# A change to a kernel

A Trainium2 kernel in raw Bass. Each change is traced through the code before it is run; then its result is given, and at the end why.

## The inputs

From the reference program:

~~~python
D_MODEL = 1024
BATCH = 1
SEQ = 128
DEPTH = 1
DEC_BATCH = 1
DEC_SEQ = 256
PAST_LEN = 128
GRID_W = 64
EPS = 1e-6
N_MOD = 6
A_HEADS = 8
A_HEAD_DIM = 64
A_V_DIM = 2 * A_HEAD_DIM
A_QK_W = A_HEADS * 2 * A_HEAD_DIM
A_V_W = A_HEADS * A_V_DIM
Q_BLOCK = 128
ROPE_BASE = 10000.0
S_INNER = 2 * D_MODEL
S_HEADDIM = 64
S_HEADS = S_INNER // S_HEADDIM
S_GROUPS = 4
S_HPG = S_HEADS // S_GROUPS
S_STATE = 128
S_CONV = 3
S_CHUNK = 128
S_CONV_CH = S_INNER + 2 * S_GROUPS * S_STATE
N_EXPERTS = 16
EC_FACTOR = 2
D_FF = 2 * D_MODEL
IN_SIZES = (A_QK_W, A_QK_W, A_V_W, S_INNER, S_CONV_CH, 2 * S_HEADS, 2 * D_MODEL)
IN_SPLIT = tuple(sum(IN_SIZES[:i + 1]) for i in range(len(IN_SIZES) - 1))
IN_WIDTH = sum(IN_SIZES)
kernel_name = 'hybrid_diffattn_ssd_ec_diffusion_step'
~~~

The reference program's inputs, by name, type and shape:

~~~text
x_prompt: float32 [1, 128, 1024]
x_sample: float32 [1, 256, 1024]
cache_k: float32 [1, 1, 128, 8, 128]
cache_v: float32 [1, 1, 128, 8, 128]
state_ssd: float32 [1, 1, 2, 32, 64, 128]
c: float32 [1, 1024]
c_ctx: float32 [1024]
w_ada: float32 [1, 1024, 6144]
b_ada: float32 [1, 6144]
g_pre_mix: float32 [1, 1024]
g_post_mix: float32 [1, 1024]
g_pre_ffn: float32 [1, 1024]
g_post_ffn: float32 [1, 1024]
w_in: float32 [1, 1024, 10304]
lam_q1: float32 [1, 64]
lam_k1: float32 [1, 64]
lam_q2: float32 [1, 64]
lam_k2: float32 [1, 64]
w_subln: float32 [1, 128]
conv_w: float32 [1, 3, 3072]
conv_b: float32 [1, 3072]
dt_bias: float32 [1, 2, 32]
a_log: float32 [1, 2, 32]
d_skip: float32 [1, 32]
w_ssd_norm: float32 [1, 2048]
w_o_attn: float32 [1, 1024, 1024]
w_o_ssd: float32 [1, 2048, 1024]
w_out: float32 [1, 1024, 1024]
w_router: float32 [1, 1024, 16]
w_gate: float32 [1, 16, 1024, 2048]
w_up: float32 [1, 16, 1024, 2048]
w_down: float32 [1, 16, 2048, 1024]
~~~

## The kernel

This version passes the check below. Parts that the changes do not touch are left out, as marked.

~~~python
import math
from contextlib import ExitStack
import numpy as np
import concourse.bass as bass
from concourse import mybir
F32 = mybir.dt.float32
U32 = mybir.dt.uint32
ALU = mybir.AluOpType
ACT = mybir.ActivationFunctionType
AX = mybir.AxisListType
P = 128
NT = 3
NTOK = NT * P
D = 1024
KT = D // P
EPS = 1e-6
CW = 512
A_HEADS, A_HD, A_VD = 8, 64, 128
S_INNER, S_HEADS, S_HD, S_GROUPS, S_STATE = 2048, 32, 64, 4, 128
S_HPG = S_HEADS // S_GROUPS
# ... lines 21 to 24 left out
LAM_INIT = 0.8 - 0.6 * math.exp(-0.3 * 0)
Q0, K0, V0 = 0, 1024, 2048
Z0, X0, B0, C0 = 3072, 5120, 7168, 7680
DT0, GA0, GS0 = 8192, 8256, 9280
# ... lines 29 to 37 stand in the diff
    todo += [("w_in", GS0 + j * CW, 0) for j in range(2)]
    todo += [("w_o_ssd", j * CW, k) for j in range(2) for k in range(2)]
# ... lines 40 to 42 left out
    return todo
MIXER_CHUNKS = mixer_chunks()
# ... lines 45 to 50 stand in the diff
        mixer[n] = by_partition(np.asarray(inputs[name])[0, k * D:(k + 1) * D, c:c + CW])
    gate, up, down = (np.asarray(inputs[n])[0] for n in ("w_gate", "w_up", "w_down"))
# ... lines 53 to 62 left out
def shape_constants():
# ... lines 64 to 68 left out
    half, nf = A_HD // 2, A_HD // 4
# ... lines 70 to 78 left out
    axis = (i % A_HD) // half
    ang = pos[axis] * inv[i % nf][:, None]
    c[:, C_COS:C_COS + 2 * P] = np.cos(ang.astype(np.float32))
# ... lines 82 to 89 stand in the diff
        self.eng, self.sem, self.n = eng, sem, 0
# ... lines 91 to 95 left out
def build(nc, t_in, t_out, consts, scratch):
    ctx = ExitStack()
    with ctx:
# ... lines 99 to 101 left out
        def sem(name):
            if name not in sems:
                sems[name] = ctx.enter_context(nc.semaphore(name))
            return sems[name]
        def at(kib, *shape):
            n = int(np.prod(shape))
            off = int(kib * 256)
            assert off + n <= 53184, (kib, shape)
            v = arena[:, off:off + n]
            if len(shape) == 1:
                return v
            names = "abcd"[:len(shape)]
            return v.rearrange(f"p ({' '.join(names)}) -> p {' '.join(names)}",
                               **{k: s for k, s in zip(names[1:], shape[1:])})
        slots = [at(16 * s, KT, CW) for s in range(FF_SLOTS)]
        cst = at(96, C_END)
        ident, tri_f, tri_b = cst[:, C_ID:C_ID + P], cst[:, C_TF:C_TF + P], cst[:, C_TB:C_TB + P]
# ... lines 119 to 141 stand in the diff
        stat = small(48)
        neg_max, row_max, row_sum, inv_sum = small(2, 2), small(2, 2), small(2, 2), small(2, 2)
# ... lines 144 to 160 stand in the diff
        ytmp = at(84.75, 512)
        junk = at(86.75, 512)
        cbm = at(88.75, 2, 2, P)
        st_out = at(90.75, 2, 512)
        BC = at(134, 8, PAD)
        BTM = at(146.25, NT, 512)
# ... lines 167 to 170 left out
        qT = at(134, A_HEADS, NTOK)
        kT = at(146, A_HEADS, 512)
# ... lines 173 to 182 stand in the diff
        o_sb = at(83, 4, P)
# ... lines 184 to 205 left out
        xeT = at(170, KT, NE, CAP)
# ... lines 207 to 212 stand in the diff
        assert NM % 2 == 0
        AT = {}
# ... lines 215 to 224 left out
        def _(pe):
            n_p, n_x, n_w, n_t = [0], [0], [0], [0]
            AT["chunk_end"] = []
            def p_written():
                pe.wait_ge(sem("p_free"), n_p[0])
            def x_written():
                pe.wait_ge(sem("x_free"), n_x[0])
# ... lines 232 to 235 left out
                    pe.wait_ge(sem("p_free"), n + k - 4)
# ... lines 237 to 239 left out
            def x_bank():
                n = n_x[0]
                n_x[0] += 1
                if n >= 4:
                    pe.wait_ge(sem("x_free"), n - 3)
                return psum[:, 4 + n % 4]
            def x_done(mm):
                mm.then_inc(sem("x_ready"), 1)
# ... lines 248 to 254 stand in the diff
            def cm_tile(w, ct, src=None, last=False):
                src = h1T if src is None else src
# ... lines 257 to 272 left out
            def ada():
                w = chunk()
                b = p_bank()
                for k in range(KT):
                    q = k % 4
                    mm = pe.matmul(b[32 * q:32 * q + 32, :], cond[:, k, :], w[:, k, :], start=k < 4, stop=k >= 4,
                                   tile_position=(0, 32 * q))
                p_done(mm)
                chunk_used()
                ada_at.append(n_p[0])
            def ada_cm(j):
# ... lines 284 to 291 stand in the diff
            AT["ada_x"] = []
            def transposes(pairs):
                b = x_bank()
                at_ = 0
                for src in pairs:
                    rows, width = src.shape[0], int(np.prod(src.shape[1:]))
                    mm = pe.transpose(b[0:width, at_:at_ + rows], src, ident[0:rows, 0:rows])
# ... lines 299 to 318 stand in the diff
                    cm_tile(w, ct, last=ct == 3)
# ... lines 320 to 380 left out
            for u, (g, t) in enumerate(units):
                if t == 0:
# ... lines 383 to 392 stand in the diff
                x_done(mm)
                first, *others = beside(g, t)
                side(first)
                if t == 0:
                    for d in range(2):
# ... lines 398 to 406 stand in the diff
                    for d in range(2):
# ... lines 408 to 424 left out
                x_done(mm)
# ... lines 426 to 436 stand in the diff
            x_written()
# ... lines 438 to 454 left out
            def rope(i):
                pe.wait_ge(sem("p_free"), AT["q"] + i + 1)
# ... lines 457 to 459 left out
            for i in range(2 * A_HEADS):
# ... lines 461 to 463 left out
# ... lines 464 to 477 stand in the diff
                    tm_tile(w, t, last=t == 2)
            AT["v"] = n_p[0]
            pairs = [(h, t) for h in range(A_HEADS) for t in range(NT)]
            NA = len(pairs)
# ... lines 482 to 488 stand in the diff
# ... lines 489 to 524 left out
                    pe.wait_ge(sem("x_free"), aT_at[i - 3])
# ... lines 526 to 554 left out
                pe.wait_ge(sem("x_free"), h2_at[t])
# ... lines 556 to 605 left out
            with pe.Fori(0, NE // GE) as g:
# ... lines 607 to 649 left out
                for n, (t, half) in enumerate([(t, half) for t in range(NT) for half in range(2)]):
# ... lines 651 to 657 left out
# ... lines 658 to 668 stand in the diff
                sp.dma_start(slots[s].rearrange("p k n -> p (k n)"), expert_w[e, c]).then_inc(sem(f"ff_slot{s}"), 16)
            def wait_used(e, c):
                if c >= 8 and c % 2:
                    sp.wait_ge(sem(f"d_ready{(c - 8) // 2}"), e + 1)
                elif c % 2:
                    sp.wait_ge(sem("gu_ready"), e * 4 + (c // 2 + 1))
                else:
                    sp.wait_ge(sem("ff_used"), e * 6 + (c // 2 + 1))
            for c in range(12):
                if c == 0:
                    sp.wait_ge(sem("ssd_over"), 1)
                if c == 2:
                    sp.wait_ge(sem("attn_over"), 1)
                if c == 4:
                    sp.wait_ge(sem("p_ready"), AT["chunk_end"][NM - 1][1])
# ... lines 684 to 690 left out
# ... lines 691 to 703 stand in the diff
                pool.tensor_tensor(out, src, stat[:, 40:41], ALU.pow).then_inc(sem("pow_done"), 1)
            def store(dst, src, waits):
# ... lines 706 to 713 stand in the diff
            def load_cs(n):
                g, t = units[n // 2]
                if n >= 4:
                    pool.wait_ge(sem("x_ready"), AT["y"][n // 2 - 2])
# ... lines 718 to 731 stand in the diff
            def y_power(u):
                power(stat[:, 8 + u % 2:9 + u % 2], stat[:, 10 + u % 2:11 + u % 2], ("yms_ready", u + 1))
            for u, (g, t) in enumerate(units):
# ... lines 735 to 739 left out
                if t == 0:
# ... lines 741 to 757 stand in the diff
            pool.wait_ge(sem("p_ready"), AT["scores"][-1])
            pool.dma_start(x[:, 0, :], t_in["x_prompt"][0]).then_inc(sem("x_again"), 16)
            pool.dma_start(x[:, 1:3, :], t_in["x_sample"][0].rearrange("(t p) d -> p t d", p=P)).then_inc(sem("x_again"), 16)
            pool.wait_ge(sem("attn_over"), 1)
            pool.dma_start(wr, t_in["w_router"][0].rearrange("(k p) n -> p k n", p=P)).then_inc(sem("wr_in"), 16)
# ... lines 763 to 765 left out
            pool.wait_ge(sem("x_ready"), AT["dispatched"])
# ... lines 767 to 775 left out
        def _(act):
# ... lines 777 to 783 left out
            def p_free(ins):
                return ins.then_inc(sem("p_free"), 1)
            def t_write():
# ... lines 787 to 812 stand in the diff
                    act.wait_ge(sem("x_ready"), AT["ada_x"][j - 2])
# ... lines 814 to 819 stand in the diff
# ... lines 820 to 823 left out
                act.wait_ge(sem("p_free"), n_p[0])
                act.activation(cc, r[:, 1:PAD + 1], ACT.Identity, scale=vec_b[:, 24 + ch:25 + ch],
                               bias=vec_b[:, 72 + ch:73 + ch]).then_inc(sem("conv_in"), 1)
# ... lines 827 to 836 left out
                act.wait_ge(sem("p_free"), n)
                t_write()
                act.activation(th, zs2[:, g % 2, t, :], ACT.Tanh).then_inc(sem("t_ready"), 1)
            def items(todo):
                prev = None
                for it in [*todo, None]:
# ... lines 843 to 855 left out
                    if prev:
# ... lines 857 to 865 stand in the diff
            act.wait_ge(sem("dt_abs"), 1)
            act.activation(t_tot, tmp_a, ACT.Exp).then_inc(sem("dt_exp"), 1)
            act.activation(a_neg, a_neg, ACT.Exp).then_inc(sem("a_exp"), 1)
# ... lines 869 to 891 left out
                    act.wait_ge(sem("ssd_over"), 1)
# ... lines 893 to 932 left out
            act.wait_ge(sem("x_free"), AT["oTa"])
# ... lines 934 to 937 left out
                act.wait_ge(sem("p_free"), n_p[0])
                if t == 0:
                    act.wait_ge(sem("attn_over"), 1)
                act.activation(xn[:, t, :], y[:, t, :], ACT.Square, accum_out=stat[:, 32 + t:33 + t]).then_inc(sem("sq_ready"), 1)
                act.wait_ge(sem("xnew_ready"), t + 1)
                act.activation(xn[:, t, :], x[:, t, :], ACT.Square, accum_out=stat[:, 32 + t:33 + t]).then_inc(sem("sq_ready"), 1)
# ... lines 944 to 960 left out
            with act.Fori(0, NE // GE) as g:
                for i in range(GE):
# ... lines 963 to 966 left out
                    for j in range(2):
                        act.wait_ge(sem(f"d_ready{j}"), g * GE + (i + 1))
                        for q in range(2):
                            c0 = j * CW + q * 2 * P
                            for dst, lo in ((stage_s, 0), (stage_p, CAP_S)):
                                cp = act.activation(dst[CAP_S * i:CAP_S * (i + 1), c0:c0 + 2 * P],
                                                    psum[HALF * q + lo:HALF * q + lo + CAP_S, 5 + j, 0:2 * P], ACT.Copy)
                        cp.then_inc(sem(f"d_free{j}"), 1)
            for t in range(NT):
                act.wait_ge(sem("comb_done"), 6 * (NE // GE - 1) + 2 * (t + 2))
                if t:
                    act.wait_ge(sem("sq_ready"), 9 + t)
                act.activation(last_junk, y[:, t, :], ACT.Square,
                               accum_out=stat[:, 32 + t:33 + t]).then_inc(sem("sq_ready"), 1)
        @block.vector
        def _(dve):
            c = Count(dve, sem("dve_step"))
            n_x, n_t, n_c = [0], [0], [0]
            z_at = {}
            def x_take():
                n = n_x[0]
                n_x[0] += 1
                dve.wait_ge(sem("x_ready"), n + 1)
                return psum[:, 4 + n % 4]
            def x_free(ins):
                return ins.then_inc(sem("x_free"), 1)
            def link(ins):
                c.do(ins)
                c.settle()
            def x_settle():
# ... lines 997 to 1050 stand in the diff
            last.then_inc(sem("pads_ready"), 1)
# ... lines 1052 to 1068 left out
            def items(todo):
                prev = None
                for it in [*todo, None]:
# ... lines 1072 to 1080 left out
                        prev[0](*prev[1:])
# ... lines 1082 to 1088 stand in the diff
            dve.tensor_tensor(tmp_a, dt, cs, ALU.min).then_inc(sem("dt_abs"), 1)
            dve.wait_ge(sem("dt_exp"), 1)
            dve.tensor_scalar(cs, t_tot, 1.0, None, ALU.add).then_inc(sem("dt_one"), 1)
# ... lines 1092 to 1116 left out
            dve.wait_ge(sem("x_ready"), n_x[0])
# ... lines 1118 to 1128 left out
            def mean_square(u):
                dve.wait_ge(sem("ysq_ready"), u + 1)
                dve.tensor_scalar(stat[:, 10 + u % 2:11 + u % 2], stat[:, 36 + u % 2:37 + u % 2], 1.0 / 512, EPS,
                                  ALU.mult, ALU.add).then_inc(sem("yms_ready"), 1)
            def rstd_of(u):
                dve.wait_ge(sem("pow_done"), pw[0] + 1)
# ... lines 1135 to 1145 left out
            for u, (g, t) in enumerate(units):
# ... lines 1147 to 1149 left out
                if t == 0:
# ... lines 1151 to 1159 stand in the diff
                    last = dve.tensor_tensor(cbm[:, u % 2, d, :], b[:, 0:P], tri, ALU.mult)
                x_free(last)
                if t < 2:
                    if t == 1:
                        dve.wait_ge(sem("x_ready"), n_x[0])
# ... lines 1165 to 1185 left out
                if t == 0:
                    for d in range(2):
                        b = x_take()
                        if g:
                            dve.wait_ge(sem("stored"), 32 * g)
# ... lines 1191 to 1200 stand in the diff
                if u:
# ... lines 1202 to 1222 left out
            dve.wait_ge(sem("p_free"), AT["gs"])
            x_settle()
            dve.memset(lam_t[:, 6:7], 0.0).then_inc(sem("ssd_over"), 1)
            for i in range(KT):
                dve.wait_ge(sem("p_free"), AT["gs"] + i + 1)
                dve.scalar_tensor_tensor(mergedT[:, i, :], gsT[:, i, :], 1.0, proj_tmp[:, i % 2, :],
                                         ALU.add, ALU.mult).then_inc(sem("merged_ready"), 1)
            for i in range(2 * A_HEADS):
                h = i % A_HEADS
                b = x_take()
                dst = qT[:, h, P:NTOK] if i < A_HEADS else kT[:, h, 2 * P:4 * P]
                c.do(dve.tensor_tensor(dst, rope_raw[:, i % 2, :], cos_t, ALU.mult))
                x_free(dve.tensor_tensor(rope_tmp, b[:, 0:2 * P], sin_t, ALU.mult))
                c.settle()
# ... lines 1237 to 1248 stand in the diff
            for i in range(NA + 5):
# ... lines 1250 to 1258 left out
                    dve.wait_ge(sem("pow_done"), pw[0] + 1)
# ... lines 1260 to 1265 left out
                    dve.wait_ge(sem("p_free"), AT["scores"][j] + 2)
# ... lines 1267 to 1278 left out
                if 3 <= i <= NA + 2:
# ... lines 1280 to 1285 left out
                    dve.tensor_tensor_reduce(out=o_junk, in0=o_sb[:, j % 4, :], in1=o_sb[:, j % 4, :],
                                             scale=1.0 / A_VD, scalar=EPS, op0=ALU.mult, op1=ALU.add,
                                             accum_out=stat[:, 16 + j % 4:17 + j % 4]).then_inc(sem("oms_ready"), 1)
                if i >= 5:
                    j = i - 5
                    h, t = divmod(j, NT)
# ... lines 1292 to 1298 stand in the diff
                dve.wait_ge(sem("p_free"), AT["attn_end"] + i + 1)
                tv = proj_tmp[:, i % 2, :]
                link(dve.scalar_tensor_tensor(tv, gaT[:, i, :], 1.0, tv, ALU.add, ALU.mult))
                dve.tensor_tensor(mergedT[:, i, :], mergedT[:, i, :], tv, ALU.add).then_inc(sem("merged_ready"), 1)
# ... lines 1303 to 1319 left out
            def residual(m, r, signal, done, sq):
                for t in range(NT):
                    dve.wait_ge(sem("sq_ready"), sq + t + 1)
                    dve.tensor_scalar(stat[:, m + t:m + t + 1], stat[:, 32 + t:33 + t], 1.0 / D, EPS, ALU.mult, ALU.add)\
                       .then_inc(sem(signal), 1)
                for t in range(NT):
                    dve.wait_ge(sem("pow_done"), pw[0] + t + 1)
                    link(dve.scalar_tensor_tensor(y[:, t, :], y[:, t, :], stat[:, r + t:r + t + 1],
                                                  Gb[:, min(t, 1), :], ALU.mult, ALU.mult))
                    dve.tensor_tensor(x[:, t, :], x[:, t, :], y[:, t, :], ALU.add).then_inc(sem(done), 1)
                pw[0] += NT
            dve.wait_ge(sem("x_again"), 32)
            def mean_square(dst, src, n, signal):
                dve.wait_ge(sem("sq_ready"), n)
                dve.tensor_scalar(dst, src, 1.0 / D, EPS, ALU.mult, ALU.add).then_inc(sem(signal), 1)
            def tile_norm(t):
                s0 = stat[:, 32 + t:33 + t]
                mean_square(stat[:, 24 + t:25 + t], s0, 3 + 2 * t + 1, "ms2_ready")
                dve.wait_ge(sem("pow_done"), pw[0] + 1)
                link(dve.scalar_tensor_tensor(y[:, t, :], y[:, t, :], stat[:, 20 + t:21 + t],
                                              Gb[:, min(t, 1), :], ALU.mult, ALU.mult))
                dve.tensor_tensor(x[:, t, :], x[:, t, :], y[:, t, :], ALU.add).then_inc(sem("xnew_ready"), 1)
                mean_square(stat[:, 4 + t:5 + t], s0, 3 + 2 * t + 2, "ms3_ready")
                dve.wait_ge(sem("pow_done"), pw[0] + 2)
                dve.tensor_scalar(xn[:, t, :], x[:, t, :], stat[:, t:t + 1], None, ALU.mult).then_inc(sem("xn2_ready"), 1)
                pw[0] += 2
            def tile_to_h2(t):
# ... lines 1347 to 1393 left out
                    dve.wait_ge(sem("x_ready"), n_x[0])
# ... lines 1395 to 1421 left out
            with dve.Fori(0, NE // GE) as g:
# ... lines 1423 to 1440 left out
                for n, (t, half) in enumerate([(t, half) for t in range(NT) for half in range(2)]):
                    dve.wait_ge(sem("comb_ready"), g * 6 + (n + 1))
                    acc = y[:, t, half * CW:(half + 1) * CW]
                    dve.tensor_tensor(acc, acc, psum[:, (7, 4)[n % 2], :], ALU.add).then_inc(sem("comb_done"), 1)
            dve.wait_ge(sem("comb_done"), 2 + 6 * (NE // GE))
            residual(24, 20, "ms4_ready", "out_ready", 9)
    return nc
def kernel(**inputs):
    import numpy as _np
# ... lines 1450 to 1473 stand in the diff
~~~

## The check

Each version is built for the chip and then run in the instruction-level simulator with its race detector on. The run must end, and the outputs must be finite and agree with the reference within bounds. A version can fail by a data race, a semaphore race, a deadlock, NaN or inf, wrong values, a read of memory that it has not written, or a refusal by the build. The simulator fills memory that was never written with NaN and refuses most reads of bytes that still belong to an earlier tile.

## Change 1, to the kernel above

~~~diff
--- before.py
+++ after.py
@@ -29,9 +29,11 @@
 PAD = NTOK + 1
 TOK = (0, P + 1, 2 * P + 1)
 FF_SLOTS = 6
-C_ID, C_TF, C_TB, C_PM, C_ON, C_COS, C_SIN, C_IO, C_SEL, C_END = 0, 128, 256, 384, 512, 640, 896, 1152, 1154, 1156
+C_ID, C_TF, C_TB, C_PM, C_ON, C_COS, C_SIN, C_IO, C_END = 0, 128, 256, 384, 512, 640, 896, 1152, 1154
+ADA_ORDER = (0, 2, 1, 3, 4, 5, 6, 7, 8, 9, 10, 11)
+V_A, V_B, V_DT, V_AL, V_DS, V_END = 0, 96, 209, 273, 337, 369
 def mixer_chunks():
-    todo = [("w_ada", j * CW, 0) for j in range(4)]
+    todo = [("w_ada", j * CW, 0) for j in ADA_ORDER[:4]]
     todo += [("w_in", B0, 0), ("w_in", C0, 0)]
     for g in range(S_GROUPS):
         todo += [("w_in", X0 + g * CW, 0), ("w_in", Z0 + g * CW, 0)]
@@ -45,6 +47,22 @@
 EC = 12
 def by_partition(block):
     return block.reshape(KT, P, -1).transpose(1, 0, 2).reshape(P, -1)
+def lay_out_small(inputs):
+    def col(name):
+        return np.asarray(inputs[name], np.float32).reshape(-1, P).T
+    def row(name):
+        return np.tile(np.asarray(inputs[name], np.float32).reshape(1, -1), (P, 1))
+    vectors = np.concatenate(
+        [col(n) for n in ("b_ada", "g_pre_mix", "g_post_mix", "g_pre_ffn", "g_post_ffn", "c_ctx", "c",
+                          "conv_w", "conv_b", "w_ssd_norm", "w_subln")]
+        + [row(n) for n in ("dt_bias", "a_log", "d_skip")], axis=1)
+    lam = np.concatenate([row(n) for n in ("lam_q1", "lam_k1", "lam_q2", "lam_k2")], axis=1)
+    x = np.concatenate([np.asarray(inputs["x_prompt"])[0], np.asarray(inputs["x_sample"])[0]])
+    x_cm = x.reshape(NTOK, KT, P).transpose(2, 1, 0).reshape(P, KT * NTOK)
+    h0 = np.asarray(inputs["state_ssd"])[0, 0].reshape(2, S_GROUPS, S_HPG * S_HD, S_STATE).transpose(0, 1, 3, 2)
+    ck = np.asarray(inputs["cache_k"])[0, 0].transpose(2, 1, 0)
+    return {n: np.ascontiguousarray(a) for n, a in
+            (("vectors", vectors), ("lam", lam), ("x_cm", x_cm), ("h0_cm", h0), ("ck_cm", ck))}
 def lay_out_weights(inputs):
     mixer = np.empty((len(MIXER_CHUNKS), P, KT * CW), np.float32)
     for n, (name, c, k) in enumerate(MIXER_CHUNKS):
@@ -82,8 +100,6 @@
     c[:, C_SIN:C_SIN + 2 * P] = np.sin(ang.astype(np.float32))
     c[:, C_IO] = i
     c[:, C_IO + 1] = i + P
-    for j in range(2):
-        c[:, C_SEL + j] = i % 32 == j
     return c
 class Count:
     def __init__(self, eng, sem):
@@ -119,23 +135,21 @@
         perm, ones = cst[:, C_PM:C_PM + P], cst[:, C_ON:C_ON + P]
         cos_t, sin_t = cst[:, C_COS:C_COS + 2 * P], cst[:, C_SIN:C_SIN + 2 * P]
         iota = cst[:, C_IO:C_IO + 2]
-        cond_rows = cst[:, C_SEL:C_SEL + 2]
         sm = [101.0]
         def small(*shape):
             v = at(sm[0], *shape)
             sm[0] += int(np.prod(shape)) / 256
             assert sm[0] <= 109
             return v
-        vec_a = small(96)
-        vec_b = small(113)
+        vecs = small(V_END)
+        vec_a, vec_b = vecs[:, V_A:V_B], vecs[:, V_B:V_DT]
+        dt_bias, a_neg, d_skip = vecs[:, V_DT:V_AL], vecs[:, V_AL:V_DS], vecs[:, V_DS:V_END]
         cond = at(109, KT, 32)
         mod = small(48, 2)
         aff1 = small(2 * KT, 2)
         aff2 = small(2 * KT, 2)
         gpost = small(2 * KT, 2)
         dt_w = at(203.5, KT, 64)
-        dt_bias, a_neg = small(64), small(64)
-        d_skip = small(S_HEADS)
         dt, cs, e_cs, dec_dt = small(NT, 64), small(NT, 64), small(NT, 64), small(NT, 64)
         e_tot, t_tot, tmp_a = small(NT, 64), small(NT, 64), small(NT, 64)
         lam_in, lam_t = at(58, 4, A_HD), small(8)
@@ -144,17 +158,17 @@
         route = small(8)
         h1T = at(110, KT, NTOK)
         mergedT = at(122, KT, NTOK)
-        x0 = at(32, NT, D)
-        rows_a, rows_b = at(44, P), at(44.5, P)
-        junk0, junk1 = at(46, D), at(50, D)
+        x_cm = at(32, KT, NTOK)
+        rdiag = at(44, NT, P)
+        cond_t = at(45.5, 32)
+        x_sq = at(46, KT, NTOK)
         raw2 = at(32, 2, PAD + 2)
         conv2 = at(35.25, 2, PAD)
         th = at(38.5, 512)
         xs = at(40.5, 4, PAD)
         xTM = at(46.75, NT, 512)
         zs2 = at(52.75, 2, NT, 512)
-        h0raw = at(64.75, 2, 4, P)
-        h0T = at(68.75, 2, 512)
+        h0T = at(64.75, 2, 2, 512)
         hT1 = at(72.75, 2, 512)
         xdec = at(76.75, 2, 512)
         y1 = at(80.75, 2, 512)
@@ -173,10 +187,8 @@
         vT = at(162, 4, D)
         oTa = at(178, A_HEADS, NTOK)
         gaT = at(190, KT, NTOK)
-        k_out = at(202, D)
         rope_raw = at(64, 2, 2 * P)
         rope_tmp = at(66, 2 * P)
-        ck_raw = at(67, D)
         prob = at(71, 2, 2, NTOK)
         amix = at(77, 2, NTOK)
         aT = at(80, 2, NTOK)
@@ -207,6 +219,7 @@
         Gb = at(199, 2, D)
         diag = at(194.5, 2, 4, P)
         mod_rows = at(89.25, 2, CW)
+        ada_slots = (slots[0], slots[1], slots[4], at(134, KT, CW))
         last_junk = at(32, D)
         mixer_w, expert_w, dt_cols = t_in["mixer_chunks"], t_in["expert_chunks"], t_in["dt_columns"]
         NM = len(MIXER_CHUNKS)
@@ -248,7 +261,10 @@
             def chunk():
                 n = n_w[0]
                 n_w[0] += 1
-                pe.wait_ge(sem(f"w_in_slot{n % 2}"), 16 * (n // 2 + 1))
+                if n in (2, 3):
+                    pe.wait_ge(sem(f"ada_in{n}"), 16)
+                    return ada_slots[n]
+                pe.wait_ge(sem(f"w_in_slot{n % 2}"), 16 * ((n - 2 if n > 3 else n) // 2 + 1))
                 return slots[n % 2]
             def chunk_used():
                 AT["chunk_end"].append(("p_ready", n_p[0]))
@@ -284,8 +300,7 @@
                 pe.wait_ge(sem("p_free"), ada_at[j])
                 b = x_bank()
                 for ct in range(4):
-                    mm = pe.matmul(b[:, 2 * ct:2 * ct + 2], mod_rows[:, j % 2, ct * P:(ct + 1) * P], cond_rows,
-                                   start=True, stop=True)
+                    mm = pe.transpose(b[:, ct * P:(ct + 1) * P], mod_rows[:, j % 2, ct * P:(ct + 1) * P], ident)
                 x_done(mm)
                 AT["ada_x"].append(n_x[0])
             ada_at = []
@@ -299,20 +314,26 @@
                     at_ += rows
                 x_done(mm)
             pe.wait_ge(sem("const_in"), 16)
-            pe.wait_ge(sem("rows_a_in"), 16 * 7)
-            transposes([rows_a[0:96, :]])
-            pe.wait_ge(sem("rows_b_in"), 16 * 4)
-            transposes([rows_b[0:113, :]])
+            pe.wait_ge(sem("x_sq_ready"), 1)
+            b = x_bank()
+            for t in range(NT):
+                for k in range(KT):
+                    mm = pe.matmul(b[:, t:t + 1], x_sq[:, k, t * P:(t + 1) * P], ones[:, 0:1],
+                                   start=k == 0, stop=k == KT - 1)
+            x_done(mm)
             pe.wait_ge(sem("cond_ready"), 1)
-            for j in range(4):
+            ada()
+            pe.wait_ge(sem("rdiag_ready"), NT)
+            b = x_bank()
+            for t in range(NT):
+                mm = pe.matmul(b[:, t * P:(t + 1) * P], ones, rdiag[:, t, :], start=True, stop=True)
+            x_done(mm)
+            for j in range(1, 4):
                 ada()
-                if j:
-                    ada_cm(j - 1)
+                ada_cm(j - 1)
             ada_cm(3)
-            pe.wait_ge(sem("xn_ready"), NT)
-            for k in range(KT):
-                transposes([x0[:, t, k * P:(k + 1) * P] for t in range(NT)])
-            x_written()
+            pe.wait_ge(sem("h1_dve"), 4 + 4)
+            pe.wait_ge(sem("h1_act"), 4)
             for _ in range(2):
                 w = chunk()
                 for ct in range(4):
@@ -383,10 +404,6 @@
                     pe.wait_ge(sem("t_used"), x_items[g])
                     for tt in range(NT):
                         transposes([xs[:, c, TOK[tt]:TOK[tt] + P] for c in range(4)])
-                    for d in range(2):
-                        pe.wait_ge(sem(f"h0_in_d{d}"), 16 * (g + 1))
-                        transposes([h0raw[:, d, c, :] for c in range(4)])
-                    AT.setdefault("h0", []).append(n_x[0])
                 b = x_bank()
                 mm = pe.matmul(b[:, 0:P], BC[:, g, TOK[t]:TOK[t] + P], BC[:, 4 + g, TOK[t]:TOK[t] + P],
                                start=True, stop=True)
@@ -398,9 +415,7 @@
                         pe.wait_ge(sem("xdec_ready"), 4 * g + d + 1)
                         pe.wait_ge(sem("x_free"), btm_at)
                         b = x_bank()
-                        for c in range(4):
-                            mm = pe.matmul(b[:, c * P:(c + 1) * P], xdec[:, d, c * P:(c + 1) * P],
-                                           BTM[:, 0, g * P:(g + 1) * P], start=True, stop=True)
+                        mm = pe.matmul(b[:, :], BTM[:, 0, g * P:(g + 1) * P], xdec[:, d, :], start=True, stop=True)
                         x_done(mm)
                         AT.setdefault("st", []).append(n_x[0])
                 if t == 1:
@@ -426,11 +441,13 @@
                 if t:
                     if t == 1:
                         pe.wait_ge(sem("x_free"), hT1_at)
+                        for d in range(2):
+                            pe.wait_ge(sem(f"h0_in_d{d}_{g % 2}"), 16 * (g // 2 + 1))
                     for d in range(2):
                         fresh = (t == 1) == (d == 0)
                         b = x_bank()
                         mm = pe.matmul(b[:, :], BC[:, 4 + g, TOK[t]:TOK[t] + P],
-                                       h0T[:, d, :] if fresh else hT1[:, d, :], start=True, stop=True)
+                                       h0T[:, g % 2, d, :] if fresh else hT1[:, d, :], start=True, stop=True)
                         x_done(mm)
             back_to_cm(len(units) - 1)
             AT["gs"] = n_p[0]
@@ -464,14 +481,6 @@
                 if i:
                     rope(i - 1)
             rope(2 * A_HEADS - 1)
-            pe.wait_ge(sem("ck_in"), 16)
-            for j in range(2):
-                transposes([ck_raw[:, (4 * j + c) * P:(4 * j + c + 1) * P] for c in range(4)])
-            AT["ck"] = n_x[0]
-            p_written()
-            for j in range(2):
-                transposes([kT[:, 4 * j + c, 0:P] for c in range(4)])
-                AT.setdefault("kout", []).append(n_x[0])
             for _ in range(2):
                 w = chunk()
                 for t in range(NT):
@@ -482,7 +491,7 @@
             assert n_p[0] % 2 == 0
             AT["attn"] = n_p[0]
             pe.wait_ge(sem("rope_done"), 2 * A_HEADS)
-            pe.wait_ge(sem("x_free"), AT["ck"])
+            pe.wait_ge(sem("ck_in"), 16)
             pe.wait_ge(sem("p_free"), AT["v"])
             aT_at = []
             pe.wait_ge(sem("cv_in"), 16)
@@ -658,11 +667,14 @@
                     mm.then_inc(sem("comb_ready"), 1)
         @block.sync
         def _(sp):
-            sp.dma_start(cst, consts).then_inc(sem("const_in"), 16)
-            for n in range(NM):
-                if n >= 2:
-                    name, value = AT["chunk_end"][n - 2]
-                    sp.wait_ge(sem(name), value)
+            sp.dma_start(vecs, t_in["vectors"]).then_inc(sem("vec_in"), 16)
+            sp.dma_start(x_cm.rearrange("p k n -> p (k n)"), t_in["x_cm"]).then_inc(sem("x_in"), 16)
+            for n in range(4):
+                sp.dma_start(ada_slots[n].rearrange("p k n -> p (k n)"), mixer_w[n])\
+                  .then_inc(sem(f"ada_in{n}" if n >= 2 else f"w_in_slot{n}"), 16)
+            for n in range(4, NM):
+                name, value = AT["chunk_end"][n - 4 if n < 6 else n - 2]
+                sp.wait_ge(sem(name), value)
                 sp.dma_start(slots[n % 2].rearrange("p k n -> p (k n)"), mixer_w[n]).then_inc(sem(f"w_in_slot{n % 2}"), 16)
             def load(e, c):
                 s = (c + 2) % FF_SLOTS
@@ -691,13 +703,9 @@
         n_store = [0]
         @block.gpsimd
         def _(pool):
-            pool.dma_start(dt_bias, t_in["dt_bias"][0].rearrange("a h -> (a h)").partition_broadcast(P)).then_inc(sem("dtp_in"), 16)
-            pool.dma_start(a_neg, t_in["a_log"][0].rearrange("a h -> (a h)").partition_broadcast(P)).then_inc(sem("dtp_in"), 16)
-            pool.dma_start(d_skip, t_in["d_skip"][0].partition_broadcast(P)).then_inc(sem("dtp_in"), 16)
-            for i, name in enumerate(("lam_q1", "lam_k1", "lam_q2", "lam_k2")):
-                pool.dma_start(lam_in[:, i, :], t_in[name][0].partition_broadcast(P)).then_inc(sem("lam_in"), 16)
+            pool.dma_start(lam_in.rearrange("p a d -> p (a d)"), t_in["lam"]).then_inc(sem("lam_in"), 16)
             pool.dma_start(dt_w.rearrange("p k n -> p (k n)"), dt_cols).then_inc(sem("dtw_in"), 16)
-            pool.memset(stat[:, 40:41], -0.5).then_inc(sem("pool_const"), 1)
+            pool.memset(stat[:, 40:43], -0.5).then_inc(sem("pool_const"), 1)
             pool.wait_ge(sem("pool_const"), 1)
             def power(out, src, waits):
                 pool.wait_ge(sem(waits[0]), waits[1])
@@ -706,8 +714,8 @@
                 pool.wait_ge(sem(waits[0]), waits[1])
                 n_store[0] += 1
                 pool.dma_start(dst, src).then_inc(sem("stored"), 16)
-            for t in range(NT):
-                power(stat[:, t:t + 1], stat[:, 4 + t:5 + t], ("ms_ready", t + 1))
+            pool.wait_ge(sem("ms_ready"), 1)
+            pool.tensor_tensor(stat[:, 0:3], stat[:, 4:7], stat[:, 40:43], ALU.pow).then_inc(sem("rstd_ready"), 1)
             pool.wait_ge(sem("x_free"), AT["csT"])
             pool.dma_start(scratch.rearrange("d t h l -> h d t l"), csT[0:32]).then_inc(sem("csT_out"), 16)
             pool.wait_ge(sem("csT_out"), 16)
@@ -718,14 +726,9 @@
                 pool.dma_start(ebuf[:, n % 4].rearrange("p h l -> p (h l)"),
                                scratch[n % 2, t, S_HPG * g:S_HPG * (g + 1), :].rearrange("h l -> (h l)")
                                .partition_broadcast(P)).then_inc(sem(f"cs_in{n % 4}"), 16)
-            state = t_in["state_ssd"][0, 0]
-            new_state = t_out["state"][0, 0]
             def load_h0(g):
-                if g:
-                    pool.wait_ge(sem("x_ready"), AT["h0"][g - 1])
                 for d in range(2):
-                    pool.dma_start(h0raw[:, d], state[d, S_HPG * g:S_HPG * (g + 1)].rearrange(
-                        "(c a) p n -> (a p) c n", a=2)).then_inc(sem(f"h0_in_d{d}"), 16)
+                    pool.dma_start(h0T[:, g % 2, d, :], t_in["h0_cm"][d, g]).then_inc(sem(f"h0_in_d{d}_{g % 2}"), 16)
             load_h0(0)
             for n in range(4):
                 load_cs(n)
@@ -741,17 +744,15 @@
                     if g + 1 < S_GROUPS:
                         load_h0(g + 1)
                     for d in range(2):
-                        store(new_state[d, S_HPG * g:S_HPG * (g + 1)].rearrange("(c a) p n -> (a p) c n", a=2),
-                              st_out[:, d].rearrange("p (c n) -> p c n", n=P), ("x_free", AT["st"][2 * g + d]))
+                        store(t_out["state"][d, g], st_out[:, d], ("x_free", AT["st"][2 * g + d]))
                 if u + 2 < len(units):
                     load_cs(2 * u + 4)
                     load_cs(2 * u + 5)
             y_power(len(units) - 1)
-            pool.wait_ge(sem("ssd_over"), 1)
-            pool.dma_start(ck_raw, t_in["cache_k"][0, 0].rearrange("s h d -> s (h d)")).then_inc(sem("ck_in"), 16)
             pool.wait_ge(sem("p_ready"), AT["q"] + 1)
+            pool.dma_start(kT[:, :, P:2 * P], t_in["ck_cm"]).then_inc(sem("ck_in"), 16)
             pool.dma_start(vT[:, 1, :], t_in["cache_v"][0, 0].rearrange("s h d -> s (h d)")).then_inc(sem("cv_in"), 16)
-            store(t_out["k"][0, 0].rearrange("s h d -> s (h d)"), k_out, ("x_free", AT["kout"][1]))
+            store(t_out["k"], kT[:, :, 0:P], ("p_free", AT["q"] + 2 * A_HEADS))
             store(t_out["v"][0, 0].rearrange("s h d -> s (h d)"), vT[:, 0, :], ("p_free", AT["v"]))
             for i in range(A_HEADS * NT):
                 power(stat[:, 12 + i % 4:13 + i % 4], stat[:, 16 + i % 4:17 + i % 4], ("oms_ready", i + 1))
@@ -787,26 +788,12 @@
                 if n_t[0]:
                     act.wait_ge(sem("t_used"), n_t[0])
                 n_t[0] += 1
-            def rows(dst, at_, src, n, s):
-                act.dma_start(dst[at_:at_ + n, :], src.rearrange("(a p) -> a p", p=P)).then_inc(sem(s), 16)
-            rows(rows_a, 80, t_in["c_ctx"], 8, "rows_a_in")
-            rows(rows_a, 88, t_in["c"][0], 8, "rows_a_in")
-            rows(rows_a, 0, t_in["b_ada"][0], 48, "rows_a_in")
-            for i, name in enumerate(("g_pre_mix", "g_post_mix", "g_pre_ffn", "g_post_ffn")):
-                rows(rows_a, 48 + 8 * i, t_in[name][0], 8, "rows_a_in")
-            act.dma_start(x0[:, 0, :], t_in["x_prompt"][0]).then_inc(sem("x_in"), 16)
-            act.dma_start(x0[:, 1:3, :], t_in["x_sample"][0].rearrange("(t p) d -> p t d", p=P)).then_inc(sem("x_in"), 16)
-            rows(rows_b, 0, t_in["conv_w"][0].rearrange("k c -> (k c)"), 72, "rows_b_in")
-            rows(rows_b, 72, t_in["conv_b"][0], 24, "rows_b_in")
-            rows(rows_b, 96, t_in["w_ssd_norm"][0], 16, "rows_b_in")
-            rows(rows_b, 112, t_in["w_subln"][0], 1, "rows_b_in")
-            act.wait_ge(sem("x_free"), 1)
-            act.activation(junk1[:, 0:16], vec_a[:, 80:96], ACT.Tanh, scale=0.5).then_inc(sem("cond_t"), 1)
-            act.wait_ge(sem("x_in"), 32)
-            for t in range(NT):
-                if t:
-                    act.wait_ge(sem("sq_ready"), t)
-                act.activation(junk0, x0[:, t, :], ACT.Square, accum_out=stat[:, 32 + t:33 + t]).then_inc(sem("sq_ready"), 1)
+            act.dma_start(cst, consts).then_inc(sem("const_in"), 16)
+            act.wait_ge(sem("vec_in"), 16)
+            act.activation(cond_t[:, 0:16], vec_a[:, 80:96], ACT.Tanh, scale=0.5).then_inc(sem("cond_t"), 1)
+            act.wait_ge(sem("x_in"), 16)
+            act.activation(x_sq.rearrange("p k n -> p (k n)"), x_cm.rearrange("p k n -> p (k n)"), ACT.Square)\
+               .then_inc(sem("x_sq_ready"), 1)
             def ada(j):
                 b = p_take()
                 if j >= 2:
@@ -814,6 +801,10 @@
                 p_free(act.activation(mod_rows[:, j % 2, :], b[:, :], ACT.Copy))
             for j in range(4):
                 ada(j)
+            act.wait_ge(sem("aff1_ready"), 2)
+            for k in range(4, KT):
+                act.activation(h1T[:, k, 0:P], x_cm[:, k, 0:P], ACT.Identity, scale=aff1[:, k, 0:1],
+                               bias=aff1[:, KT + k, 0:1]).then_inc(sem("h1_act"), 1)
             def conv_in(i, ch):
                 b = p_take()
                 r, cc = raw2[:, i % 2], conv2[:, i % 2]
@@ -857,9 +848,8 @@
                         prev[0](*prev[1:])
                     prev = nxt
             act.wait_ge(sem("pads_ready"), 1)
-            act.wait_ge(sem("x_free"), 2)
+            act.wait_ge(sem("vec_ready"), 1)
             items([("x", 4 + j, c_) for j in range(2) for c_ in range(4)])
-            act.wait_ge(sem("dtp_in"), 48)
             for lo, n in ((0, 1), (1, 2)):
                 b = p_take()
                 p_free(act.activation(dt[:, lo:lo + n, :], b[:, 0:64 * n].rearrange("p (t h) -> p t h", h=64), ACT.Copy))
@@ -997,54 +987,55 @@
                 dve.wait_ge(sem("x_free"), n_x[0])
             def wide(v, n):
                 return v.unsqueeze(2).broadcast_to([v.shape[0], v.shape[1], n])
+            dve.wait_ge(sem("vec_in"), 16)
+            link(dve.tensor_scalar(cond_t[:, 16:32], vec_a[:, 80:96], 0.5, None, ALU.mult))
+            dve.memset(cond[:, :, 2:32], 0.0)
+            dve.wait_ge(sem("cond_t"), 1)
+            dve.scalar_tensor_tensor(cond[:, :, 0:2].rearrange("p k c -> p c k"), cond_t[:, 0:16].rearrange("p (c k) -> p c k", c=2),
+                                     1.0, cond_t[:, 16:32].rearrange("p (c k) -> p c k", c=2), ALU.add, ALU.mult)\
+               .then_inc(sem("cond_ready"), 1)
+            dve.tensor_scalar(vec_b[:, 112:113], vec_b[:, 112:113], 1.0 - LAM_INIT, None, ALU.mult)
+            dve.tensor_scalar(vec_b[:, 0:96], vec_b[:, 0:96], 0.5, None, ALU.mult).then_inc(sem("vec_ready"), 1)
             b = x_take()
-            x_free(dve.tensor_copy(vec_a, b[:, 0:96]))
+            x_free(dve.tensor_scalar(stat[:, 4:7], b[:, 0:3], 1.0 / D, EPS, ALU.mult, ALU.add))
+            x_settle()
+            dve.memset(lam_t[:, 7:8], 0.0).then_inc(sem("ms_ready"), 1)
+            dve.wait_ge(sem("const_in"), 16)
+            dve.wait_ge(sem("rstd_ready"), 1)
+            for t in range(NT):
+                dve.tensor_scalar(rdiag[:, t, :], ident, stat[:, t:t + 1], None, ALU.mult).then_inc(sem("rdiag_ready"), 1)
             b = x_take()
-            dve.tensor_scalar(vec_b[:, 0:96], b[:, 0:96], 0.5, None, ALU.mult)
-            dve.tensor_scalar(vec_b[:, 112:113], b[:, 112:113], 1.0 - LAM_INIT, None, ALU.mult)
-            x_free(dve.tensor_copy(vec_b[:, 96:112], b[:, 96:112]))
+            x_free(dve.tensor_tensor(x_cm, x_cm, b[:, 0:NTOK].unsqueeze(1).broadcast_to([P, KT, NTOK]), ALU.mult))
             x_settle()
-            dve.wait_ge(sem("cond_t"), 1)
-            dve.memset(cond[:, :, 2:32], 0.0)
-            link(dve.tensor_scalar(junk1[:, 16:32], vec_a[:, 80:96], 0.5, None, ALU.mult))
-            dve.scalar_tensor_tensor(cond[:, :, 0:2].rearrange("p k c -> p c k"), junk1[:, 0:16].rearrange("p (c k) -> p c k", c=2),
-                                     1.0, junk1[:, 16:32].rearrange("p (c k) -> p c k", c=2), ALU.add, ALU.mult)\
-               .then_inc(sem("cond_ready"), 1)
-            def normalise(out_of, src_of, m, r, signal, done, sq):
-                for t in range(NT):
-                    dve.wait_ge(sem("sq_ready"), sq + t + 1)
-                    dve.tensor_scalar(stat[:, m + t:m + t + 1], stat[:, 32 + t:33 + t], 1.0 / D, EPS, ALU.mult, ALU.add)\
-                       .then_inc(sem(signal), 1)
-                for t in range(NT):
-                    dve.wait_ge(sem("pow_done"), pw[0] + t + 1)
-                    dve.tensor_scalar(out_of(t), src_of(t), stat[:, r + t:r + t + 1], None, ALU.mult)\
-                       .then_inc(sem(done), 1)
-                pw[0] += NT
             pw = [0]
-            normalise(lambda t: x0[:, t, :], lambda t: x0[:, t, :], 4, 0, "ms_ready", "xn_ready", 0)
-            dve.wait_ge(sem("lam_in"), 64)
+            dve.wait_ge(sem("lam_in"), 16)
             link(dve.tensor_tensor(lam_in[:, 0:4:2, :], lam_in[:, 0:4:2, :], lam_in[:, 1:4:2, :], ALU.mult))
             dve.tensor_reduce(lam_t[:, 0:2], lam_in[:, 0:4:2, :], AX.X, ALU.add).then_inc(sem("lam_dot"), 1)
-            def ada_cm(j):
+            def ada_cm(s):
+                j = ADA_ORDER[s]
+                m4 = mod[:, 4 * j:4 * j + 4, :]
                 b = x_take()
-                x_free(dve.tensor_tensor(mod[:, 4 * j:4 * j + 4, :], b[:, 0:8].rearrange("p (a c) -> p a c", c=2),
-                                         wide(vec_a[:, 4 * j:4 * j + 4], 2), ALU.add))
-            def affine(dst, sc, sh, gain):
-                dve.scalar_tensor_tensor(dst[:, 0:KT, :], mod[:, sc:sc + KT, :], 1.0, wide(vec_a[:, gain:gain + KT], 2),
-                                         ALU.add, ALU.mult)
-                link(dve.tensor_copy(dst[:, KT:2 * KT, :], mod[:, sh:sh + KT, :]))
-            for j in range(4):
-                ada_cm(j)
-            x_settle()
-            affine(aff1, 8, 0, 48)
-            dve.memset(lam_t[:, 7:8], 0.0)
-            def to_cm(dst, aff):
-                for k in range(KT):
-                    b = x_take()
-                    dve.tensor_scalar(dst[:, k, 0:P], b[:, 0:P], aff[:, k, 0:1], aff[:, KT + k, 0:1], ALU.mult, ALU.add)
-                    x_free(dve.tensor_scalar(dst[:, k, P:NTOK], b[:, P:NTOK], aff[:, k, 1:2], aff[:, KT + k, 1:2],
-                                             ALU.mult, ALU.add))
-            to_cm(h1T, aff1)
+                parts = b[:, :].rearrange("p (a q r) -> p a r q", a=4, q=4)[:, :, 0:2, :]
+                x_free(dve.tensor_reduce(m4, parts, AX.X, ALU.add))
+                x_settle()
+                link(dve.tensor_tensor(m4, m4, wide(vec_a[:, 4 * j:4 * j + 4], 2), ALU.add))
+            def affine(dst, sc, sh, gain, lo=0, n=KT):
+                dve.scalar_tensor_tensor(dst[:, lo:lo + n, :], mod[:, sc + lo:sc + lo + n, :], 1.0,
+                                         wide(vec_a[:, gain + lo:gain + lo + n], 2), ALU.add, ALU.mult)
+                return dve.tensor_copy(dst[:, KT + lo:KT + lo + n, :], mod[:, sh + lo:sh + lo + n, :])
+            for half in range(2):
+                ada_cm(2 * half)
+                ada_cm(2 * half + 1)
+                affine(aff1, 8, 0, 48, 4 * half, 4).then_inc(sem("aff1_ready"), 1)
+                dve.wait_ge(sem("aff1_ready"), half + 1)
+                for k in range(4 * half, 4 * half + 4):
+                    if not half:
+                        dve.tensor_scalar(h1T[:, k, 0:P], x_cm[:, k, 0:P], aff1[:, k, 0:1], aff1[:, KT + k, 0:1],
+                                          ALU.mult, ALU.add)
+                    dve.tensor_scalar(h1T[:, k, P:NTOK], x_cm[:, k, P:NTOK], aff1[:, k, 1:2], aff1[:, KT + k, 1:2],
+                                      ALU.mult, ALU.add).then_inc(sem("h1_dve"), 1)
+            dve.wait_ge(sem("h1_act"), 4)
+            dve.wait_ge(sem("h1_dve"), KT)
             dve.wait_ge(sem("x_ready"), n_x[0])
             for col in (0, P + 1, PAD + 1):
                 last = dve.memset(raw2[:, :, col:col + 1], 0.0)
@@ -1082,7 +1073,6 @@
                     prev = nxt
             items([("x", 4 + j, c_) for j in range(2) for c_ in range(4)])
             dve.wait_ge(sem("p_free"), AT["dt"])
-            dve.wait_ge(sem("dtp_in"), 48)
             bias3 = dt_bias.unsqueeze(1).broadcast_to([P, NT, 64])
             link(dve.tensor_tensor(dt, dt, bias3, ALU.add))
             link(dve.tensor_scalar(cs, dt, -1.0, None, ALU.mult))
@@ -1151,9 +1141,6 @@
                     for tt in range(NT):
                         b = x_take()
                         x_free(dve.tensor_copy(xTM[:, tt, :], b[:, :]))
-                    for d in range(2):
-                        b = x_take()
-                        x_free(dve.tensor_copy(h0T[:, d, :], b[:, :]))
                     x_settle()
                 b = x_take()
                 for d, tri in ((0, tri_f), (1, tri_b)):
@@ -1191,10 +1178,11 @@
                         x_free(dve.tensor_copy(st_out[:, d, :], b[:, :]))
                 if t == 1:
                     for d in range(2):
+                        dve.wait_ge(sem(f"h0_in_d{d}_{g % 2}"), 16 * (g // 2 + 1))
                         b = x_take()
                         tt = 1 + d
                         link(dve.tensor_tensor(hT1[:, d].rearrange("p (h e) -> p h e", e=S_HD),
-                                               h0T[:, d].rearrange("p (h e) -> p h e", e=S_HD),
+                                               h0T[:, g % 2, d].rearrange("p (h e) -> p h e", e=S_HD),
                                                wide(e_tot[:, tt, 32 * d + 8 * g:32 * d + 8 * g + 8], S_HD), ALU.mult))
                         x_free(dve.tensor_tensor(hT1[:, d], hT1[:, d], b[:, :], ALU.add))
                 items(beside(g, t))
@@ -1237,12 +1225,6 @@
                 x_settle()
                 dve.tensor_tensor(dst, dst, rope_tmp, ALU.add).then_inc(sem("rope_done"), 1)
                 dve.wait_ge(sem("rope_done"), i + 1)
-            for j in range(2):
-                b = x_take()
-                x_free(dve.tensor_copy(kT[:, 4 * j:4 * j + 4, P:2 * P], b[:, :].rearrange("p (h s) -> p h s", s=P)))
-            for j in range(2):
-                b = x_take()
-                x_free(dve.tensor_copy(k_out[:, j * 512:(j + 1) * 512], b[:, :]))
             NA = A_HEADS * NT
             keys = lambda i: P if i % NT == 0 else NTOK
             late = []
@@ -1292,7 +1274,7 @@
                     b = x_take()
                     x_free(dve.tensor_scalar(oTa[:, h, t * P:(t + 1) * P], b[:, 0:P], vec_b[:, 112:113], None, ALU.mult))
             x_settle()
-            affine(aff2, 32, 24, 64)
+            link(affine(aff2, 32, 24, 64))
             dve.tensor_tensor(gpost[:, 0:KT, :], mod[:, 16:24, :], wide(vec_a[:, 56:64], 2), ALU.mult)
             link(dve.tensor_tensor(gpost[:, KT:2 * KT, :], mod[:, 40:48, :], wide(vec_a[:, 72:80], 2), ALU.mult))
             for i in range(KT):
@@ -1450,24 +1432,26 @@
     import concourse.bacc as _bacc
     from concourse import mybir as _mybir
     from concourse.bass_utils import run_bass_kernel_spmd as _run
-    names = ["x_prompt", "x_sample", "cache_k", "cache_v", "state_ssd", "c", "c_ctx", "b_ada",
-             "g_pre_mix", "g_post_mix", "g_pre_ffn", "g_post_ffn", "lam_q1", "lam_k1", "lam_q2", "lam_k2",
-             "w_subln", "conv_w", "conv_b", "dt_bias", "a_log", "d_skip", "w_ssd_norm", "w_router"]
+    names = ["x_prompt", "x_sample", "cache_v", "w_router"]
     nc = _bacc.Bacc("TRN2", target_bir_lowering=False, num_devices=1)
     arrays, t_in, t_out = {}, {}, {}
     f32 = _mybir.dt.float32
     given = {name: _np.ascontiguousarray(inputs[name]) for name in names}
     given.update(lay_out_weights(inputs))
+    given.update(lay_out_small(inputs))
     for name, a in given.items():
         arrays["in_" + name] = a
         t_in[name] = nc.dram_tensor("in_" + name, a.shape, f32, kind="ExternalInput").ap()
     arrays["shape_consts"] = shape_constants()
     consts = nc.dram_tensor("shape_consts", (P, C_END), f32, kind="ExternalInput").ap()
-    outs = {"xp": (1, P, D), "xs": (1, 2 * P, D), "k": (1, 1, P, A_HEADS, 2 * A_HD),
-            "v": (1, 1, P, A_HEADS, A_VD), "state": (1, 1, 2, S_HEADS, S_HD, S_STATE)}
+    outs = {"xp": (1, P, D), "xs": (1, 2 * P, D), "k": (2 * A_HD, A_HEADS, P),
+            "v": (1, 1, P, A_HEADS, A_VD), "state": (2, S_GROUPS, S_STATE, S_HPG * S_HD)}
     for name, shape in outs.items():
         t_out[name] = nc.dram_tensor("out_" + name, shape, f32, kind="ExternalOutput").ap()
     scratch = nc.dram_tensor("cs_rows", (2, NT, S_HEADS, P), f32, kind="Internal").ap()
     build(nc, t_in, t_out, consts, scratch)
     r = _run(nc, [arrays], core_ids=[0])
-    return tuple(r.results[0]["out_" + name] for name in outs)
+    got = {name: r.results[0]["out_" + name] for name in outs}
+    got["k"] = _np.ascontiguousarray(got["k"].transpose(2, 1, 0))[None, None]
+    got["state"] = _np.ascontiguousarray(got["state"].transpose(0, 1, 3, 2)).reshape(1, 1, 2, S_HEADS, S_HD, S_STATE)
+    return tuple(got[name] for name in outs)
~~~

### Trace

1. The hunks in order.
- Constants: C_SEL dropped; ADA_ORDER and the V_* offsets added; ada chunks reordered to 0, 2, 1, 3.
- lay_out_small: five host-prepared arrays. shape_constants loses the selector.
- Buffers: vecs holds 369 floats; x_cm at 32, rdiag at 44, cond_t at 45.5, x_sq at 46, h0T now two-deep at 64.75; k_out and ck_raw go; ada_slots adds slots[4] and at(134).
- PE: chunk() waits, ada_cm by transpose, sum-of-squares and broadcast matmuls, h1_dve/h1_act waits; the h0 transposes go, the state matmul is one instruction, and the ck and k transposes go.
- SP: vectors, x_cm and four ada chunks. Pool: fewer loads, one 3-wide pow signalling rstd_ready, new h0 loads and stores.
- ACT: row loads and the three Square instructions on x0 go; one Square into x_sq and half of h1T are added.
- DVE: normalise and to_cm go; cond, rstd, ada_cm and affine are rewritten; h0 and k copies go.
- kernel(): names and output shapes, with host transposes.

2. Vector layout. The columns are 48 + 4·8 + 8 + 8 = 96 for V_A, then 72 + 24 + 16 + 1 = 113, reaching 209, then 64, 64 and 32, reaching 369 = V_END. The old small() calls also totalled 96 + 113 + 64 + 64 + 32 = 369, so the small area does not grow. ACT and DVE both wait `vec_in` 16 before the first read. The in-place halving of vec_b[:, 0:96] ends in `vec_ready`, which ACT waits on before its items. Closed.

3. Overlap of the new startup buffers. x_cm takes 8·384·4 = 12 KiB, 32 to 44; rdiag 1.5 KiB to 45.5; cond_t 128 bytes; x_sq 46 to 58; lam_in starts at 58. None overlap. ada_slots use 0–16, 16–32, 64–80 and 134–150, also disjoint from these. Could raw2's pad memsets hit x_cm while ACT reads it? DVE first does `dve.wait_ge(sem("h1_act"), 4)` and `h1_dve` KT = 8. The loop makes 4 + 4 increments of h1_dve and ACT makes 4 of h1_act, so those waits are met exactly.

4. Weight chunks. n = 0 and 1 wait 16 on w_in_slot0 and w_in_slot1; n = 2 and 3 wait 16 on ada_in2 and ada_in3; n = 4 waits 16·(2//2 + 1) = 32 on slot 0; n = 6 waits 48. SP loads n = 4 after chunk_end[0], n = 5 after chunk_end[1], n = 6 after chunk_end[4]. That matches slot reuse. h0T sits on slots[4], but load_h0(0) follows the csT waits on Pool, and the csT work on PE comes after the ada matmuls.

5. Startup chain. PE waits const_in and x_sq_ready, then sums with `ones[:, 0:1]` into columns 0, 1 and 2 of one x bank. Does `start` at t = 1 destroy t = 0? The PSUM page of the Trainium skill says first_mm clears bits over the bank, not data, and each column's group finishes before the next begins, so column 0 survives. DVE writes stat[:, 4:7], settles, and signals ms_ready; Pool does pow over stat[:, 0:3] with stat[:, 40:43], which it filled with -0.5, and signals rstd_ready. DVE builds rdiag, PE broadcasts it, DVE scales x_cm. PE takes x banks as sums, broadcast, then ada_cm 0 to 3; DVE takes them in that order. No cycle here.

6. ada_cm arithmetic. mod_rows holds four partial sums at rows 32q + r. After the transpose, column ct·128 + 32q + r is viewed as (a q r), r 0:2 is kept, and AX.X sums q. In the first half ADA_ORDER gives j = 0 and 2, so mod 0–3 and 8–11 are ready for affine(lo=0, n=4). The second half has j = 1 and 3, giving 4–7 and 12–15. Every read is of written mod.

7. h0T reuse. For g = 0 to 3 the waits on h0_in_d{d}_{g%2} are 16, 16, 32, 32, matching the loads. The exact point of load_h0(g + 1) relative to the last readers of that half lies partly in lines left out; it is not judged. The later reuse of kT's first 128 columns against the k store is likewise not shown.

8. Removed increments. Two semaphores lost their startup increments.
- pow_done: the three startup power() calls used it, and normalise added NT to pw. Now Pool signals rstd_ready and `pw = [0]` starts at 0 without that addition. Later waits are relative to pw[0], so the shown ones stay consistent.
- sq_ready: the removed loop was `act.activation(junk0, x0[:, t, :], ACT.Square, accum_out=...).then_inc(sem("sq_ready"), 1)`, three increments. Its replacement signals x_sq_ready. Who else still counts on those three?

9. The later users of sq_ready are absolute. tile_norm has `mean_square(stat[:, 24 + t:25 + t], s0, 3 + 2 * t + 1, "ms2_ready")` and then `3 + 2 * t + 2`; the tail has `residual(24, 20, "ms4_ready", "out_ready", 9)` and ACT's `act.wait_ge(sem("sq_ready"), 9 + t)`. No hunk touches any of these. The old count: startup 3, two per tile for three tiles makes 9, then three more make 12. The offset 3 is exactly that startup 3, and the offset 9 includes it. Could left-out lines supply three more? Unchanged lines supplied the same amount before, when wait 4 at t = 0 had to mean startup 3 plus the first Square of y; the total falls by 3 regardless.

10. The new count, traced at t = 0. ACT issues Square of y[:, 0, :], sq_ready goes from 0 to 1. ACT then stops at `act.wait_ge(sem("xnew_ready"), t + 1)`, value 1. DVE in tile_norm(0) stops at sq_ready ≥ 4. DVE increments xnew_ready only after that mean_square, after Pool's pow (fed by ms2_ready) and after the add into x. ACT needs DVE and DVE needs three more increments that only ACT could make past its wait. Both queues are held; nothing else shown increments sq_ready. The stop holds on every schedule.

11. Weighing. The startup, mod and chunk paths close on their own waits. The two unseen points in step 7 could give an earlier race but nothing printed shows one. The sq_ready shortfall is certain: the run should stall after attention, in the first tile's post-mix norm, with ACT on xnew_ready and DVE on sq_ready. The forecast is a deadlock.

Verdict before the run: it deadlocks (chance of passing: 3 in 100).

### Result

The version deadlocked.

~~~text
DeadlockException: Deadlock detected!
simulate(): machine quiescent with 41 timeline(s) still parked — deadlock:
  core 0 I-2088: parked on SemWait { wait: SyncWait { sync_type: semaphore, id: 132, ant_name: Some("xn2_ready"), wait_mode: sem_ge_imm, wait_value: Some(1), wait_reg: None }, receive_overhead_ns: 12 }
  core 0 I-3372: parked on SemWait { wait: SyncWait { sync_type: semaphore, id: 105, ant_name: Some("p_ready"), wait_mode: sem_ge_imm, wait_value: Some(158), wait_reg: None }, receive_overhead_ns: 0 }
  core 0 I-3683: parked on SemWait { wait: SyncWait { sync_type: semaphore, id: 176, ant_name: Some("ms2_ready"), wait_mode: sem_ge_imm, wait_value: Some(1), wait_reg: None }, receive_overhead_ns: 35 }
[cut]
~~~

## Trying a fix

Steps 8 to 10 found this fault. In the cut message, I-3683 waits for `ms2_ready` 1 and I-2088 for `xn2_ready` 1, both downstream of the `sq_ready` wait for 4. The repair lowers all four printed `sq_ready` baselines by 3.

~~~diff
--- before.py
+++ after.py
@@ -966,5 +966,5 @@
                 act.wait_ge(sem("comb_done"), 6 * (NE // GE - 1) + 2 * (t + 2))
                 if t:
-                    act.wait_ge(sem("sq_ready"), 9 + t)
+                    act.wait_ge(sem("sq_ready"), 6 + t)
                 act.activation(last_junk, y[:, t, :], ACT.Square,
                                accum_out=stat[:, 32 + t:33 + t]).then_inc(sem("sq_ready"), 1)
@@ -1317,10 +1317,10 @@
             def tile_norm(t):
                 s0 = stat[:, 32 + t:33 + t]
-                mean_square(stat[:, 24 + t:25 + t], s0, 3 + 2 * t + 1, "ms2_ready")
+                mean_square(stat[:, 24 + t:25 + t], s0, 2 * t + 1, "ms2_ready")
                 dve.wait_ge(sem("pow_done"), pw[0] + 1)
                 link(dve.scalar_tensor_tensor(y[:, t, :], y[:, t, :], stat[:, 20 + t:21 + t],
                                               Gb[:, min(t, 1), :], ALU.mult, ALU.mult))
                 dve.tensor_tensor(x[:, t, :], x[:, t, :], y[:, t, :], ALU.add).then_inc(sem("xnew_ready"), 1)
-                mean_square(stat[:, 4 + t:5 + t], s0, 3 + 2 * t + 2, "ms3_ready")
+                mean_square(stat[:, 4 + t:5 + t], s0, 2 * t + 2, "ms3_ready")
                 dve.wait_ge(sem("pow_done"), pw[0] + 2)
                 dve.tensor_scalar(xn[:, t, :], x[:, t, :], stat[:, t:t + 1], None, ALU.mult).then_inc(sem("xn2_ready"), 1)
@@ -1426,5 +1426,5 @@
                     dve.tensor_tensor(acc, acc, psum[:, (7, 4)[n % 2], :], ALU.add).then_inc(sem("comb_done"), 1)
             dve.wait_ge(sem("comb_done"), 2 + 6 * (NE // GE))
-            residual(24, 20, "ms4_ready", "out_ready", 9)
+            residual(24, 20, "ms4_ready", "out_ready", 6)
     return nc
 def kernel(**inputs):
~~~

The tile waits become 1 to 6 and the final ones 7 to 9, equal to the nine `Square` increments that remain. The ACT waits at the tail become 7 and 8. No buffer or increment changes. The remaining risk is an absolute `sq_ready` wait in left-out lines, or a later fault such as reuse of `kT` while its prompt columns are being stored, which the deadlock would have hidden. Passing is likely. Chance of passing: 83 in 100.

The patched version passed the check.

The pass confirms that the four lowered waits end the deadlock with nothing else changed; the run tested them together, no hunk alone, and the patched version was not run on a chip. The patch cures the fault: each wait again asks for an increment that is made, and no order is added. It gives up no overlap and no part of the change. The forecast's left-out waits and `kT` reuse were named as risks only.

## Why change 1 failed

The deciding rule comes from the code: a wait above every value that its semaphore can reach never ends. The hang page of the Trainium skill lists unsatisfiable semaphore waits as a cause of hangs, so a chip would hang too; not run. Before the change, the startup Squares made three increments, which are the whole of the offset 3 and part of the offset 9; the six tile Squares make the rest of the 9.

The trace in hindsight. The forecast was right, and steps 9 and 10 decided it. Step 8 is false in "Two semaphores lost their startup increments": `rows_a_in`, `rows_b_in`, `dtp_in` and `xn_ready` lose theirs as well, but the diff removes their printed waits along with them. Step 1 is false in giving ACT "half of h1T": ACT writes only `h1T[:, k, 0:P]` for k = 4 to 7, four of the 24 slices of 128 columns, and DVE writes the rest. Step 5 is false in saying that Pool's pow is "over stat[:, 0:3]": it reads `stat[:, 4:7]` as the base and writes `stat[:, 0:3]`. Step 4's placing of `load_h0(0)` after the `slots[4]` reads rested partly on left-out lines, and step 7 left its two points open for the same reason. The patched version keeps those places unchanged, so its pass shows no simulator failure there and settles nothing about the chip.

To carry over. When a change deletes instructions that increment a semaphore kept in use elsewhere, recount every absolute wait on that semaphore to the end of the kernel, constants such as `3 + 2 * t + 1` and a passed base of 9 included.
